# A change to a kernel

A Trainium2 kernel in Tile. Each change is traced through the code before it is run; then its result is given, and at the end why.

## The inputs

From the reference program:

~~~python
D_MODEL = 2048
BATCH = 1
SEQ = 1024
DEPTH = 1
D_MIX = D_MODEL
SB_HEADS = 8
SB_HEAD_DIM = 128
SB_WIDTH = SB_HEADS * SB_HEAD_DIM
DF_HEADS = 8
DF_QK_DIM = 64
DF_V_DIM = 2 * DF_QK_DIM
DF_WIDTH = DF_HEADS * DF_V_DIM
ROPE_DIM = DF_QK_DIM // 4
ROPE_THETA = 500000.0
PLE_DIM = 256
Q_BLOCK = 128
NORM_EPS = 1e-6
SUBLN_EPS = 1e-5
LAMBDA_STD = 0.1
IN_SIZES = (SB_WIDTH, SB_WIDTH, SB_WIDTH, SB_WIDTH,
            DF_HEADS * 2 * DF_QK_DIM, DF_HEADS * 2 * DF_QK_DIM,
            DF_WIDTH, DF_WIDTH)
IN_COLS = sum(IN_SIZES)
kernel_name = "hybrid_stickbreak_diffattn_ple"
_drawn_inputs = setup_inputs
def setup_inputs(seed: int = 0) -> dict:
    key = jax.random.key(seed)
    ks = jax.random.split(key, 16)
    f32 = jnp.float32
    nrm = lambda k, shape, scale: jax.random.normal(k, shape, f32) * scale
    return {
        "x": nrm(ks[0], (BATCH, SEQ, D_MODEL), 1.0),
        "p": nrm(ks[1], (DEPTH, BATCH, SEQ, PLE_DIM), 1.0),
        "norm_mix_g": 1.0 + nrm(ks[2], (DEPTH, D_MODEL), 0.02),
        "w_in": nrm(ks[3], (DEPTH, D_MODEL, IN_COLS), D_MODEL ** -0.5),
        "lambda_q1": nrm(ks[4], (DEPTH, DF_QK_DIM), LAMBDA_STD),
        "lambda_k1": nrm(ks[5], (DEPTH, DF_QK_DIM), LAMBDA_STD),
        "lambda_q2": nrm(ks[6], (DEPTH, DF_QK_DIM), LAMBDA_STD),
        "lambda_k2": nrm(ks[7], (DEPTH, DF_QK_DIM), LAMBDA_STD),
        "subln_g": 1.0 + nrm(ks[8], (DEPTH, DF_V_DIM), 0.02),
        "w_out": nrm(ks[9], (DEPTH, D_MIX, D_MODEL), D_MIX ** -0.5),
        "norm_ple_g": 1.0 + nrm(ks[10], (DEPTH, D_MODEL), 0.02),
        "w_ple_gate": nrm(ks[11], (DEPTH, D_MODEL, D_MODEL), D_MODEL ** -0.5),
        "w_ple_proj": nrm(ks[12], (DEPTH, PLE_DIM, D_MODEL), PLE_DIM ** -0.5),
        "norm_final_g": 1.0 + nrm(ks[13], (D_MODEL,), 0.02),
    }
def setup_inputs(seed=0):
    import zlib
    import numpy as np
    out = dict(_drawn_inputs(seed))
    spreads = {}
    factors = {'norm_mix_g': 3.93,
     'lambda_k1': 6.312,
     'lambda_q2': 6.707,
     'subln_g': 69.371,
     'norm_ple_g': 200.0,
     'norm_final_g': 21.283,
     'p': 3.172,
     'w_ple_gate': 4.517,
     'w_ple_proj': 3.175}
    for name, (base, spread) in spreads.items():
        noise = np.random.default_rng([zlib.crc32(name.encode()), seed]).standard_normal(out[name].shape)
        drawn = base * np.exp(spread * noise) if base else spread * noise
        out[name] = __import__('jax').numpy.asarray(drawn.astype(out[name].dtype))
    for name, factor in factors.items():
        out[name] = (out[name] * factor).astype(out[name].dtype)
    return out
~~~

## The kernel

This version passes the check below. Parts that the changes do not touch are left out, as marked.

~~~python
import math
from collections import deque
from contextlib import ExitStack
from functools import partial
import numpy as np
import concourse.bass as bass
import concourse.tile as tile
from concourse import mybir
from concourse import bacc as _bacc
from concourse.bass_utils import run_bass_kernel_spmd
F32 = mybir.dt.float32
F32R = mybir.dt.float32r
# ... lines 13 to 16 left out
P = 128
D = 2048
S = 1024
HALF = 512
NK = D // P
H = 8
# ... lines 23 to 25 left out
KT = [2 * pc + k2 + 8 * kh for pc in range(4) for k2 in range(2) for kh in range(2)]
# ... lines 27 to 42 left out
def _body(ctx, nc, tc, ap):
    PSUM = bass.MemoryType.PSUM
    const = ctx.enter_context(tc.tile_pool(name="const", bufs=1))
    xp = ctx.enter_context(tc.tile_pool(name="xp", bufs=1))
    wp = ctx.enter_context(tc.tile_pool(name="wp", bufs=2))
    ev = ctx.enter_context(tc.tile_pool(name="ev", bufs=1))
    pp = ctx.enter_context(tc.tile_pool(name="pp", bufs=2, space=PSUM))
    dram = ctx.enter_context(tc.tile_pool(name="dram", bufs=1, space=bass.MemoryType.DRAM))
    V, G, A, T = nc.vector, nc.gpsimd, nc.scalar, nc.tensor
    gvec = const.tile([P, 3, NK], F32, name="gvec", tag="gvec")
# ... lines 53 to 74 left out
        V.tensor_scalar(lam, lam, LAM0, None, op0=ALU.add)
    lastadd, lastx, lastw, lastsig = [None], [None], [None], [None]
    def rstd_from(ms, scale, eps_t, eps, out, t):
        A.activation(out, ms, AF.Ln, bias=eps_t[:, 0:1], scale=scale)
        A.activation(out, out, AF.Exp, scale=-0.5)
        V.scalar_tensor_tensor(t, ms, eps / scale, out, op0=ALU.add, op1=ALU.mult)
        V.scalar_tensor_tensor(t, t, -0.5 * scale, out, op0=ALU.mult, op1=ALU.mult)
        V.scalar_tensor_tensor(out, t, 1.5, out, op0=ALU.add, op1=ALU.mult)
    class SumSq:
        def __init__(self, pool, tag, bufs=1, sq=("sq", 2)):
# ... lines 85 to 88 left out
        def add(self, t, eng=G):
# ... lines 90 to 121 left out
    def wprep(wsrc, pc, by_halves=False, later=False):
        raw = wp.tile([P, 2, 2, 2, P], F32, name="wraw", tag="wraw", bufs=2)
        hi = wp.tile([P, 2, 2, 2, P], F32R, name="whi", tag="whi")
        lo = wp.tile([P, 2, 2, 2, P], F32R, name="wlo", tag="wlo")
        def split(o):
# ... lines 127 to 172 left out
    def unit(X, acc=None, mid=None):
        if acc is None:
            acc = [pp.tile([P, HALF], F32, name=f"acc{c}", tag="acc", bufs=2) for c in range(2)]
        for pc in range(4):
# ... lines 177 to 179 left out
            for c in range(2):
                for j in range(4):
                    k2, kh = j // 2, j % 2
                    xh, xl = X[pc * 2 + k2 + 8 * kh]
                    first = pc == 0 and j == 0
                    last = pc == 3 and j == 3
# ... lines 186 to 196 left out
    h_d = dram.tile([2, NK, P, HALF], F32, name="h_d", tag="h_d")
    part_d = dram.tile([8, P, HALF], F32, name="part_d", tag="part_d")
# ... lines 199 to 203 left out
    def mixed(half, hd, t):
        ph, second, i = (0 if hd >= H else 1), hd % H >= 4, hd % 4
        S1, S2, S3, S4 = [comb_d[ph, j, i] for j in range(4)]
# ... lines 207 to 222 left out
        G.dma_start(S2, t, accum_op=ALU.add)
        G.dma_start(S4, t, accum_op=ALU.add)
    def attention(at, pz, half, hd, q, qz, K, KL, VV, sg, vg):
# ... lines 226 to 261 left out
        def weights(rb, c):
# ... lines 263 to 265 left out
            if sb:
                def one():
                    pt = at.tile([P, S], F32, name="pt", tag="pt")
# ... lines 269 to 275 left out
                def two():
                    pt, bt = ws[rb]
# ... lines 278 to 355 left out
        def mix(pr, g):
# ... lines 357 to 360 left out
            for j in range(2):
                blk = 2 * (pr + g) + j
                vv = VV[blk // 4]
                last = blk == nb - 1
# ... lines 365 to 371 left out
                T.matmul(av, vv[:, 0, blk % 4, :], wl, start=False, stop=last)
            if not last:
# ... lines 374 to 378 left out
            def summed():
                V.reduce_sum(sm[:, 0, :], av4[:, 0:3, :].rearrange("p a b -> p b a"), axis=AX.X)
                if sb:
                    V.tensor_tensor(sg[:, ms_], av, sg[:, ms_], op=ALU.mult)
                    if pr == 1:
                        mixed(half, hd, sg)
# ... lines 385 to 387 left out
            def squared():
                sq = ev.tile([P, 2 * P], F32, name="sqv", tag="sm", bufs=5)
                A.activation(sq, av, AF.Square)
                V.scalar_tensor_tensor(sg[:, ms_], av, subg[:, 0:1], sg[:, ms_], op0=ALU.mult, op1=ALU.mult)
# ... lines 392 to 401 left out
        def norm(pr):
# ... lines 403 to 411 left out
            def step():
# ... lines 413 to 415 left out
                V.tensor_tensor(sg[:, ms_], sg[:, ms_], rs_, op=ALU.mult)
                if pr == 1:
                    mixed(half, hd, sg)
# ... lines 419 to 438 left out
        else:
            s0, s1, s2, t0 = [0, 2], [5, 8], [12, 15], 19
            last = t0 + gap * (n0 - 1)
            s3 = [last + 1, last + 5]
            ss = [s0, s1, s2, s3]
            t1 = s3[-1] + LATD[half]
            tv = s1[-1] + 2
        steps = [(t, partial(weights, rb, c)) for rb, ts in enumerate(ss) for c, t in enumerate(ts)]
        steps.append((tv, values))
        for pr, t, n in ((0, t0, n0), (1, t1, n1)):
            for g in range(n):
                if g:
                    steps.append((t + gap * g, partial(mix, pr, g - 1)))
                steps.append((t + gap * g, partial(turn, pr, g)))
            steps.append((t + gap * n + (2 if sb and half and pr else 0), partial(mix, pr, n - 1)))
            if not sb:
                steps.append((t + gap * n + (7 if tight else NORM_LAT), partial(norm, pr)))
        return steps
    with tc.tile_pool(name="at", bufs=2) as at, tc.tile_pool(name="pz", bufs=2, space=PSUM) as pz:
# ... lines 458 to 461 left out
        PLACE = {
            "A11": [("x", kt) for kt in KT[0:4]],
            "A12": [("x", kt) for kt in KT[4:8]],
            "S2": [("x", kt) for kt in KT[8:12]],
            "S4": [("x", kt) for kt in KT[12:16]],
            "S1": [("at", t) for t in ("q", "k", "k2", "v2")],
            "S3": [("at", t) for t in ("v", "pt", "pt", "q")],
            "A22": [("at", t) for t in ("k", "k2", "v2", "v")],
# ... lines 470 to 473 left out
            return ev.tile([P, HALF], F32, name="hc", tag="f", bufs=4)
        class Seven:
            def __init__(self, w, n):
                self.w = w
                self.units = [(ph, u) for ph in range(2) for u in range(n)]
                self.wq, self.XC, self.T = {}, {}, {}
                self.made, self.late, self.slot = [], 0, 0
# ... lines 481 to 487 stand in the diff
                    hi = xp.tile([P, HALF], F32R, name=f"c{nm}h", tag=f"xh{t}")
                    lo = xp.tile([P, HALF], F32R, name=f"c{nm}l", tag=f"xl{t}")
                    return hi, lo
                hl = at.tile([P, 2, HALF], F32R, name=f"c{nm}", tag=t, bufs=2)
                return hl[:, 0, :], hl[:, 1, :]
            def split(self, nm, i, hi, lo, gain=None, raw=None, apart=False):
                raw = lo.bitcast(F32) if raw is None else raw
# ... lines 495 to 504 left out
                if apart:
                    self.soon.append((self.slot + 1, low))
# ... lines 507 to 518 left out
            def load(self, u, parts=((0, slice(0, 4 * P)), (1, slice(0, 4 * P))), between=None):
# ... lines 520 to 522 left out
                for i, nm in enumerate(("A11", "A12")):
# ... lines 524 to 534 left out
            def begin(self):
# ... lines 536 to 539 left out
                for n, (ph, u) in enumerate(self.units):
                    for nm, fn in self.sources(n):
                        self.todo.append(((u, ph, nm), nm == "S4", fn, partial(self.wload, n + 2, 22) if nm == "S4" else None))
# ... lines 543 to 559 left out
            def sources(self, n):
# ... lines 561 to 574 left out
                own = [("A11", lambda: self.B[11]), ("A12", lambda: self.B[21])] if ph else []
                return own + [("S2", t2), ("S1", lambda: self.T["T1"]), ("S3", t3), ("S4", lambda: b22_), ("A22", t4)]
            def whigh(self):
                i = len(self.made)
                if i == len(self.todo):
                    return
                _, minus, fn, _ = self.todo[i]
                src = fn()
                pool, tag = WRING[i % len(WRING)]
                if pool == "wp":
                    t = wp.tile([P, 2, 4 * P], F32R, name="wpr", tag=tag)
                else:
                    t = at.tile([P, 2, 4 * P], F32R, name="wpr", tag=tag, bufs=BUFS.get(tag, 2))
                if minus:
                    A.activation(t[:, 0], src, AF.Copy, scale=-1.0)
                else:
                    A.copy(t[:, 0], src)
                self.made.append((src, t))
            def wlow(self):
                i = self.late
                if i == len(self.todo):
                    return
                self.late += 1
                key, minus, _, then = self.todo[i]
                src, t = self.made[i]
                self.made[i] = None
                if minus:
                    V.scalar_tensor_tensor(t[:, 1], src, -1.0, t[:, 0].bitcast(F32), op0=ALU.mult, op1=ALU.subtract)
                else:
                    V.tensor_tensor(t[:, 1], src, t[:, 0].bitcast(F32), op=ALU.subtract)
                self.wq[key] = t[:, 0], t[:, 1]
                if then:
                    then()
            def flush(self):
                while self.late < len(self.todo):
                    self.whigh()
                    self.wlow()
                while self.soon:
                    self.slot += 1
                    self.due()
            def due(self):
                fns = [fn for n, fn in self.soon if n <= self.slot]
                self.soon = [e for e in self.soon if e[0] > self.slot]
                for fn in fns:
# ... lines 619 to 626 stand in the diff
                self.due()
                for _ in range(3 if len(self.xq) > 8 and not self.calm else 2):
                    e = next((e for e in self.xq if e[0] <= self.slot), None)
                    if e:
                        self.xq.remove(e)
                        e[1]()
            def prod(self, u, ph, nm, o, start):
                self.product(u, ph, nm, o, start, tick=self.ticks and bool(side.q))
                if u == 7 and self.ended:
                    for k in range(4):
                        del self.XC[nm, k]
                self.after(u, ph, nm)
                self.step()
# ... lines 640 to 644 left out
        def xsrc(hf, kt):
            return ap["xT"][kt * P:(kt + 1) * P, hf * HALF:hf * HALF + HALF]
        def gcol(kt):
            return gvec[:, 0, kt:kt + 1]
# ... lines 649 to 653 left out
        def split1(c, i):
            nm = ("A11", "A12")[c]
            gv.split(nm, i, *gv.places(PLACE[nm][i], nm), gain=gcol(KX[0][i][c]), raw=raw1[i][:, c, :])
# ... lines 657 to 662 left out
        def combine(i):
            ka, kb = KX[0][i]
            (a2, b2), (a1, b1) = raw2[i], (raw1[i][:, 0, :], raw1[i][:, 1, :])
            def one():
                gv.split("A22", i, *gv.places(PLACE["A22"][i], "A22"), gain=gcol(kb), raw=b2)
# ... lines 668 to 673 left out
        def divide(nm, i):
            raw = {"S1": raw2[i][1], "S3": raw2[i][0], "S2": raw1[i][:, 0, :], "S4": raw1[i][:, 1, :]}[nm]
            gv.split(nm, i, *gv.places(PLACE[nm][i], nm), gain=gcol(KX[0][i][0]) if nm == "S3" else None, raw=raw)
        def vput(o, ph, hf, blk, u):
            G.dma_start((vg_d if ph else vghalf_d)[hf, blk, u], o)
# ... lines 679 to 694 left out
        V.tensor_scalar(gneg, gvec[:, 0, :], -1.0, None, op0=ALU.mult)
# ... lines 696 to 699 left out
        todo = deque([partial(split1, 1, i) for i in range(4)])
        todo.insert(2, partial(cast0, *parts[2]))
        todo.append(partial(cast1, *parts[2]))
        for i in range(4):
            todo.extend(combine(i))
            todo.extend(partial(divide, nm, i) for nm in (("S2", "S1", "S4") if i < 2 else ("S2", "S1")))
        todo.extend(partial(divide, "S3", i) for i in range(4))
# ... lines 707 to 711 left out
        for u in range(0, H, 2):
            aa = [pp.tile([P, HALF], F32, name="pa", tag="acc", bufs=2) for _ in range(2)]
            for i in range(2):
                gv.product(u + i, 0, "A11", aa[i], True)
                s1 = ftile()
                if u == 0:
                    some(3)
                A.copy(s1, aa[i])
                st_ = G.dma_start(vgpart_d[u + i], s1)
                if (u, i) == (2, 1):
                    with tc.issue_after(st_.ins):
                        G.dma_start(subg, ap["subg"])
                        G.dma_start(lamv, ap["lamv"])
                        G.dma_start(ident, ap["ident"])
                        G.dma_start(masks, ap["masks"])
                if u + 2 + i < H:
                    casts[u + 2 + i] = gv.load(u + 2 + i)[0]
                else:
                    s1s[i] = ev.tile([P, HALF], F32, name="s1", tag="sq", bufs=2)
# ... lines 731 to 736 left out
            for i in range(2):
                gv.product(u + i, 0, "A12", aa[i], False)
# ... lines 739 to 752 left out
                if u == H - 2:
                    for _ in range(2):
                        gv.whigh()
                        if len(gv.made) > 1:
                            gv.wlow()
# ... lines 758 to 810 left out
        def load_x1(i):
# ... lines 812 to 814 left out
            nc.sync.dma_start(lo.bitcast(F32), h_d[1, kt])
# ... lines 816 to 820 left out
        def after(u, ph, nm):
            if u < H - 1:
                return
            if ph == 0:
                gv.xq.extend((gv.slot + 2, load_x(nm, i)) for i in range(4))
            elif nm in ("S2", "S4"):
                gv.xq.extend((gv.slot + 2, load_x1(i + (4 if nm == "S4" else 0))) for i in range(4))
        gv.after = after
        prod = gv.prod
        def rest_of(st_, first):
            u, ph, b, c, s1, u2 = st_
            nm, o_, t, hf, blk = ("A22", b, s1, 0, 0) if first else ("S4", c, u2, 1, 1)
            prod(u, ph, nm, o_, False)
            o = ftile()
            V.tensor_tensor(o, o_, t, op=ALU.add)
            vput(o, ph, hf, blk, u)
        late = deque(partial(divide, "S4", i) for i in (2, 3))
        prev = None
        for ph in range(2):
            for u in range(H):
                last = ph == 1 and u == H - 1
# ... lines 842 to 846 left out
                s1 = s1s.pop(u) if early else ev.tile([P, HALF], F32, name="s1", tag="sq", bufs=2)
                if ph:
                    a = pp.tile([P, HALF], F32, name="pa", tag="acc", bufs=2)
                    prod(u, ph, "A11", a, True)
                    A.copy(s1, a)
                    if prev:
                        rest_of(prev, True)
                elif not early:
                    nc.sync.dma_start(s1, vgpart_d[u])
                if ph == 0 and u % 3 == 0:
                    b, c = [pp.tile([P, HALF], F32, name="pb", tag="acc", bufs=2) for _ in range(2)]
                else:
                    bc = pz.tile([P, 2, HALF], F32, name="pbc", tag="z")
                    b, c = bc[:, 0, :], bc[:, 1, :]
                prod(u, ph, "S2", b, True)
                u2 = at.tile([P, HALF], F32, name="u2", tag="sg", bufs=3)
                V.tensor_tensor(u2, b, s1, op=ALU.add)
# ... lines 864 to 867 left out
                def p2():
                    prod(u, ph, "A12", a, False)
                    o = ftile()
                    V.tensor_tensor(o, a, r[1, 0], op=ALU.add)
                    vput(o, ph, 1, 0, u)
                if ph:
                    rest_of(prev, False)
                    if not last:
                        p2()
                    prod(u, ph, "S1", c, True)
                else:
                    if prev:
                        rest_of(prev, True)
                    prod(u, ph, "S1", c, True)
                    if prev:
                        rest_of(prev, False)
                prod(u, ph, "S3", b, False)
                u3 = at.tile([P, HALF], F32, name="u3", tag="sg", bufs=3)
                V.tensor_tensor(u3, b, s1, op=ALU.add)
                if ph:
                    V.tensor_tensor(u3, u3, r[0, 1], op=ALU.add)
                o = ftile()
                V.tensor_tensor(o, c, u3, op=ALU.add)
                vput(o, ph, 0, 1, u)
                if ph:
                    V.tensor_tensor(s1, s1, r[0, 0], op=ALU.add)
                prev = u, ph, b, c, s1, u2
                if last:
                    p2()
                if ph:
                    gv.xq.extend((gv.slot + 3, fn) for fn in squares(u))
                    A.dma_start(h_d[1, KT[8 + u]], xsrc(1, KT[8 + u]))
                if ph == 0 and u < 4:
                    gv.xq.extend((gv.slot + 3, fn) for fn in visit(u))
                if ph == 0 and u in (4, 5, 6):
                    gv.xq.extend((gv.slot + 3, load_x(nm, i)) for i in ((0,), (1,), (2, 3))[u - 4] for nm in ("A11", "A12"))
# ... lines 904 to 907 left out
        for i in range(4):
            X1[KT[i]], X1[KT[4 + i]] = gv.XC["A11", i], gv.XC["A12", i]
# ... lines 910 to 913 left out
        def norms():
            t = ev.tile([P, HALF], F32, name="ssq", tag="ssq")
            for hf in (1, 0):
                ps = pp.tile([P, HALF], F32, name="ssps", tag="t")
                T.matmul(ps, ones, ssa[hf], start=True, stop=True)
                side.later(1 if hf else 3, partial(rstd_from, ps, 1.0 / NK, eps6, EPS, ssa[hf], t))
                rstds[hf] = ssa[hf]
# ... lines 921 to 924 left out
        def load_x0(kt):
            hi = xp.tile([P, HALF], F32R, name=f"xh{kt}", tag=f"xh{kt}")
            lo = xp.tile([P, HALF], F32R, name=f"xl{kt}", tag=f"xl{kt}")
            nc.sync.dma_start(lo.bitcast(F32), h_d[0, kt])
            def split():
# ... lines 930 to 932 left out
            return split
        op = Seven(lambda u, ph, k: ap["w_out"][u, ph, k], 8)
        tw_d = dram.tile([8, 2, P, 2, HALF], F32, name="tw_d", tag="tw_d")
# ... lines 936 to 938 left out
        SUMS = "S1", "S2", "S3", "S4"
        def load_operand(ph, nm, i, eng=nc.sync):
            hi, lo = op.places(PLACE[nm][i], nm)
            a, b = KA[ph][i]
            src = {"A11": mixed_d[1, a], "A12": mixed_d[1, b], "A22": mixed_d[0, b]}.get(nm)
            if src is None:
                src = comb_d[ph, SUMS.index(nm), i]
            eng.dma_start(lo.bitcast(F32), src)
# ... lines 947 to 955 stand in the diff
        def gate_operand(nm, i, eng):
            hi, lo = op.places(GPLACE[nm][i], "g" + nm)
            src = {"A11": h_d[1, i], "A12": h_d[1, i + 8], "A22": h_d[0, i + 8]}.get(nm)
            if src is None:
                src = hcomb_d[SUMS.index(nm), i]
            gain = {"A11": i, "A12": i + 8, "A22": i + 8, "S3": i}.get(nm)
            if gain is not None:
# ... lines 963 to 971 stand in the diff
        nsq = [0, 0, 0, 0]
        def add_squares(k, s):
            n = nsq[k]
            nsq[k] += 1
            G.dma_start(sq_d[k, n % 2], s, **(dict(accum_op=ALU.add) if n > 1 else {}))
        def row_squares(hf, o):
            n = nsq[3]
# ... lines 979 to 981 left out
            add_squares(2 * hf, t)
        def put(o, ph, hf, ch):
            if ph:
                G.dma_start(h_d[hf, ch], o)
                op.soon.append((op.slot + 1, partial(row_squares, hf, o)))
            else:
                G.dma_start(h_d[hf, ch], o, accum_op=ALU.add)
        def after(u, ph, nm):
            if u == 7 and ph == 0:
                op.xq.extend((op.slot + 2, load_operand(1, nm, i)) for i in range(4))
            elif u == 7:
                op.calm = True
                for e in NEXT.get(nm, ()):
                    gate_loads(*e)
        op.after = after
        op.extra = 8, 12
        prod, product, wload, xq = op.prod, op.product, op.wload, op.xq
# ... lines 999 to 1003 left out
        def weights_first(u, t0, t1):
            def load():
# ... lines 1006 to 1009 left out
                def cast(k):
                    if not hl:
                        hl.extend(wp.tile([P, 2, 4 * P], F32R, name=f"wf{nm}", tag=f"w{nm}") for nm in ("hi", "lo"))
                    hi, lo = hl
                    A.copy(hi[:, k], raw[:, k])
                    def low():
                        V.tensor_tensor(lo[:, k], raw[:, k], hi[:, k].bitcast(F32), op=ALU.subtract)
                        op.wq[u, 0, ("A11", "A12")[k]] = hi[:, k], lo[:, k]
                    side.later(1, low)
                side.add([(t1 - t0 + 1.5 * k, partial(cast, k)) for k in range(2)])
            side.add([(t0, load)])
        def last_steps():
            operands("A11", (8.5, 18), (8.6, 20), (9.5, 26), (9.6, 28))
            weights_first(0, 17.5, 24.5)
            operands("A12", (17.6, 29), (17.7, 31), (18.5, 35), (18.6, 37))
            weights_first(1, 24.6, 32.5)
            operands("S2", (25.5, 39), (25.6, 41), (29.5, 59), (29.6, 63))
# ... lines 1027 to 1030 left out
            operands("S4", (33.5, 67), (38.5, 70), (42.5, 73), (45.5, 75))
            operands("S1", (48.5, 67), (52.5, 69), (54.5, 72), (70.5, 81))
            operands("S3", (71.5, 84), (80.5, 89), (80.6, 91), (82.5, 94))
            operands("A22", (83.5, 98), (84.5, 101), (98.5, 108), (98.6, 110))
            side.add([(86.5, begun)])
            side.add([(92.5, op.whigh), (93.5, led), (94.5, led), (95.5, led)])
# ... lines 1037 to 1040 left out
        def led():
            op.whigh()
            op.wlow()
        for half in (1, 0):
# ... lines 1045 to 1047 left out
            G.dma_start(cs, ap["rope"][:, :, tsl])
            for hd in (ORDER0, ORDER1)[half]:
# ... lines 1050 to 1052 left out
                if half == 0 and hd == H + 1:
                    side.add([(1.6, partial(A.preload_act_table_set, "natural_log_exp_and_others"))])
                vg = []
                def load_vg(vg=vg, hd=hd, half=half):
                    for i in range(2):
                        vg.append(f32t(("vf", "gf")[i]))
# ... lines 1059 to 1062 left out
                if half == 1 and hd == ORDER1[-1]:
                    def swap(pc):
                        for i, kt in enumerate((pc * 2, pc * 2 + 8, pc * 2 + 1, pc * 2 + 9)):
                            side.add([(XLAT + 4 * i, load_x0(kt))])
                    side.add([(8 * pc + 7, partial(swap, pc)) for pc in range(4)])
                def store_k(hd=hd, qk=qk, half=half):
                    if half == 1:
                        G.dma_start(k_d[hd].rearrange("p (a b) -> p a b", a=2), qk[1][:, :, 0:HALF])
                        if hd >= H:
                            G.dma_start(kl_d[hd - H], qk["kl"][:, 0, :])
                def two_accs():
                    return [pp.tile([P, HALF], F32, name=f"acc{c}", tag="acc", bufs=2) for c in range(2)]
                sg = at.tile([P, HALF], F32, name="sg", tag="sg", bufs=3)
                fast = 0 < hd < H or (half == 0 and hd == H)
                def gate(sg=sg, vg=vg, fast=fast):
                    gf = vg[1]
                    if fast:
                        lastsig[0] = A.activation(sg, gf, AF.Sigmoid)
                    else:
                        A.activation(sg, gf, AF.Exp, scale=-1.0)
                        A.activation(sg, sg, AF.Ln, bias=1.0)
                        A.activation(sg, sg, AF.Exp, scale=-1.0)
                def gated(sg=sg, vg=vg):
                    V.tensor_tensor(sg, sg, vg[1], op=ALU.mult)
                acc = two_accs()
                if sb:
# ... lines 1089 to 1104 left out
                    side.add([(28, partial(taken, 0)), (31, partial(taken, 1))])
# ... lines 1106 to 1111 left out
                else:
                    def taken(c, acc=acc, qk=qk, rstd=rstd, store_k=store_k):
                        f, sw = f32t("qk"), f32t("sw")
                        if c == 0:
                            t = at.tile([P, 2, HALF], F32R, name="q", tag="q")
                            if nqz[0] % 8 < 2:
                                qzs[nqz[0] % 2] = at.tile([P, 2, HALF], F32R, name="qz", tag="qz")
                                G.memset(qzs[nqz[0] % 2].bitcast(F32), 0.0)
# ... lines 1120 to 1145 left out
                        steps = [lambda: V.stream_shuffle(sw, f, SWAP),
# ... lines 1147 to 1149 left out
                                 high, partial(low, 0), partial(low, 1)]
                        side.add(zip(ROPE[c], steps))
                    side.add([(28, partial(taken, 0)), (31, partial(taken, 1))])
                    unit(X, acc=acc)
                    vacc = two_accs()
                    def normed(i, vacc=vacc, vg=vg, rstd=rstd):
                        vg.append(f32t(("vf", "gf")[i]))
                        V.tensor_tensor(vg[i], vacc[i], rstd, op=ALU.mult)
                    side.add([(28, partial(normed, 0)), (31, partial(normed, 1)), (33, gate), (37, gated)])
# ... lines 1159 to 1162 left out
                if half == 0:
                    k2 = at.tile([P, 2, HALF], F32R, name="k2", tag="k2")
                    G.dma_start(k2.rearrange("p a b -> p (a b)"), k_d[hd])
                    if not sb:
                        G.dma_start(KL[:, 1, :], kl_d[hd - H])
                    v2 = at.tile([P, 2, 4, P], F32R, name="v2", tag="v2")
                    G.dma_start(v2.rearrange("p a b c -> p (a b c)"), v_d[hd])
                    K.append(k2)
                    VV.append(v2)
                side.add(attention(at, pz, half, hd, q, qz, K, KL, VV, sg, vg))
                if hd >= H:
                    for kt in (2 * (hd - H), 2 * (hd - H) + 1):
                        if half == 0 and kt in KT[8:]:
                            continue
                        with tc.issue_after(lastw[0].ins):
                            nc.sync.dma_start(h_d[1 - half, kt], xsrc(1 - half, kt))
        for u in range(0, 8, 2):
            for nm in ("A11", "A12"):
                if nm == "A11":
                    aa = []
                for i in range(2):
                    if nm == "A11":
                        aa.append(pp.tile([P, HALF], F32, name="pa", tag="acc", bufs=2))
                    product(u + i, 0, nm, aa[i], nm == "A11", tick=True)
                    o = ftile()
                    A.copy(o, aa[i])
                    if nm == "A12":
                        put(o, 0, 1, u + i)
                    else:
                        nc.sync.dma_start(part_d[u + i], o)
                        if u == 4:
                            s1s[i] = ev.tile([P, HALF], F32, name="s1", tag="sq", bufs=2)
                            nc.sync.dma_start(s1s[i], part_d[i])
        op.ticks = True
        gneg = ev.tile([P, NK], F32, name="gneg", tag="zm", bufs=1)
        V.tensor_scalar(gneg, gvec[:, 1, :], -1.0, None, op0=ALU.mult)
        def wg(u, ks, b):
            return ap["w_gate"][u, ks, b // 10 - 1][:, b % 10 - 1, :]
        raws = {}
        def first_load(u, nm):
            if u == 7 and nm == "A12":
                t = [at.tile([P, 4 * P], F32, name="wraw1", tag="awl") for _ in range(2)]
            elif u < 8:
                w = wp.tile([P, 2, 4 * P], F32, name="wraw", tag="wraw", bufs=2)
                t = [w[:, ks, :] for ks in range(2)]
            if u < 8:
                raws[u, nm] = t
                for ks in range(2):
                    nc.sync.dma_start(t[ks], wg(u, ks, 11 if nm == "A11" else 21))
            if u == 7 and nm == "A12" or u == 8 and nm == "A11":
# ... lines 1213 to 1216 left out
        def last_load(u, nm):
            if u < 8:
                w = wp.tile([P, 2, 4 * P], F32, name="wraw", tag="wraw", bufs=2)
                raws[u, nm] = [w[:, ks, :] for ks in range(2)]
                nc.sync.dma_start(w, tw_d[u, int(nm == "A22")])
        def second_load(u, ks, b):
            nc.sync.dma_start(raws[u % 2, ks, b], wg(u, ks, b))
        def second_hook(u, ks):
            if (u, ks) == (6, 1):
                last_load(0, "S3")
                last_load(0, "A22")
        def second_places():
            for n, (ks, b) in enumerate((ks, b) for ks in range(2) for b in (12, 11, 22, 21)):
                raws[1, ks, b] = xp.tile([P, 4 * P], F32, name="wraw3", tag=f"x{'hl'[n % 2]}{KT[n // 2]}")
                second_load(1, ks, b)
        def second_diffs(u, ks):
            b11, b12, b21, b22 = [raws[u % 2, ks, b] for b in (11, 12, 21, 22)]
            V.tensor_tensor(b11, b12, b11, op=ALU.subtract)
            t2 = at.tile([P, 4 * P], F32, name="T2", tag="awl")
            V.tensor_tensor(t2, b22, b11, op=ALU.subtract)
            V.tensor_tensor(b12, b12, b22, op=ALU.subtract)
            V.tensor_tensor(b21, b21, t2, op=ALU.subtract)
            if 1 <= u < 7:
# ... lines 1240 to 1247 stand in the diff
        for u in range(8):
            for nm in ("A11", "A12"):
                for ks in range(2):
                    gate_weights.append(((u, "g" + nm, ks), False, lambda u=u, nm=nm, ks=ks: raws[u, nm][ks],
                                         partial(first_load, u + 1, nm) if ks else None))
        for u in range(8):
            for nm in ("S2", "S1", "S4"):
                for ks in range(2):
                    fn = {"S2": partial(second_diffs, u, ks), "S1": lambda u=u, ks=ks: raws[u % 2, ks, 11], "S4": lambda u=u, ks=ks: raws[u % 2, ks, 22]}[nm]
                    gate_weights.append(((u, "g" + nm, ks), nm == "S4", fn, partial(second_hook, u, ks) if nm == "S4" else None))
        for u in range(8):
            for nm in ("S3", "A22"):
                for ks in range(2):
                    gate_weights.append(((u, "g" + nm, ks), False, lambda u=u, nm=nm, ks=ks: raws[u, nm][ks],
                                         partial(last_load, u + 1, nm) if ks else None))
        op.todo += gate_weights
        op.ended = {12: partial(first_load, 0, "A11"), 21: partial(first_load, 0, "A12")}
        prev = None
        def sums(u, hq, a2, b1):
            a1, b2 = hq[:, 0, :], hq[:, 1, :]
            ga, ma, gb, mb = [g[:, k:k + 1] for k in (u, u + 8) for g in (gvec[:, 1, :], gneg)]
            def store(nm, v):
                nc.sync.dma_start(hcomb_d[SUMS.index(nm), u], v)
            def one():
                A.activation(b2, b2, AF.Copy, scale=gb)
                V.scalar_tensor_tensor(b2, a2, ga, b2, op0=ALU.mult, op1=ALU.add)
                store("S1", b2)
                V.tensor_tensor(a2, a2, a1, op=ALU.subtract)
                store("S3", a2)
            def two():
                V.scalar_tensor_tensor(a1, a1, ma, b2, op0=ALU.mult, op1=ALU.add)
                store("S2", a1)
                V.scalar_tensor_tensor(b1, b1, mb, a1, op0=ALU.mult, op1=ALU.add)
                store("S4", b1)
            return one, two
        hrows = {}
        def rest_of(st_, first):
            u, ph, b, c, s1, u2, hq = st_
            nm, o_, t, hf, ch = ("A22", b, s1, 0, u) if first else ("S4", c, u2, 1, u + 8)
            prod(u, ph, nm, o_, False)
# ... lines 1288 to 1293 stand in the diff
                    lag = {6: 10, 7: 7}.get(u, 1)
                    op.soon.extend((op.slot + lag + i, fn) for i, fn in enumerate(sums(u, hq, hrows.pop((u, 0)), hrows.pop((u, 1)))))
        praws = []
        def embedding_load(half, tag):
            for k in range(2):
                praw = ev.tile([P, HALF], F32, name="praw", tag=tag, bufs=4)
                nc.sync.dma_start(praw, ap["pT"][k * P:(k + 1) * P, half * HALF:half * HALF + HALF])
                praws.append(praw)
# ... lines 1302 to 1328 left out
        for ph in range(2):
            for u in range(8):
                r = {}
                for e in ((1, u + 8), (1, u), (0, u + 8), (0, u)) if ph else ():
                    r[e] = ev.tile([P, HALF], F32, name="hr", tag="xt", bufs=4)
                    nc.sync.dma_start(r[e], h_d[e])
                early = ph == 0 and u in s1s
                s1 = s1s.pop(u) if early else ev.tile([P, HALF], F32, name="s1", tag="sq", bufs=2)
                if ph:
                    a = pp.tile([P, HALF], F32, name="pa", tag="acc", bufs=2)
                    prod(u, ph, "A11", a, True)
                    A.copy(s1, a)
                    if prev:
# ... lines 1342 to 1347 stand in the diff
                    bc = pz.tile([P, 2, HALF], F32, name="pbc", tag="z")
                    b, c = bc[:, 0, :], bc[:, 1, :]
                hq = at.tile([P, 2, HALF], F32, name="hq", tag="qz") if ph else None
                prod(u, ph, "S2", b, True)
                u2 = at.tile([P, HALF], F32, name="u2", tag="sg", bufs=3)
                V.tensor_tensor(u2, b, s1, op=ALU.add)
                if ph:
                    V.tensor_tensor(u2, u2, r[1, u + 8], op=ALU.add)
                def p2():
                    prod(u, ph, "A12", a, False)
                    V.tensor_tensor(hq[:, 0, :], a, r[1, u], op=ALU.add)
                    put(hq[:, 0, :], ph, 1, u)
# ... lines 1360 to 1378 stand in the diff
                if ph:
                    V.tensor_tensor(s1, s1, r[0, u], op=ALU.add)
                prev = u, ph, b, c, s1, u2, hq
                if ph == 0 and 1 <= u < 5:
                    for nm, i in (("A11", u - 1), ("A12", u - 1)):
                        xq.append((op.slot + 3, load_operand(1, nm, i, A)))
        rest_of(prev, True)
# ... lines 1386 to 1392 stand in the diff
                for k in range(4):
                    xh, xl = op.XC["g" + nm, 4 * ks + k]
                    w = slice(k * P, k * P + P)
                    T.matmul(o, wh[:, w], xh, start=start and ks + k == 0, stop=False, skip_group_check=True)
                    T.matmul(o, wh[:, w], xl, start=False, stop=False, skip_group_check=True)
                    T.matmul(o, wl[:, w], xh, start=False, stop=ks == 1 and k == 3, skip_group_check=True)
                if u == 7:
                    for e in GNEXT.get((nm, ks), ()):
                        gate_loads(*e)
                op.step()
        def norm(tiles):
# ... lines 1404 to 1411 left out
            def step():
                t = at.tile([P, HALF], F32, name="nt", tag="sg", bufs=3)
# ... lines 1414 to 1416 left out
            op.soon.extend([(op.slot + 1, roots), (op.slot + 2, step)])
        def load_sums(half, tags):
            r = []
            for i, (pool, tag, n) in enumerate(tags):
                r.append(pool.tile([P, HALF], F32, name="sums", tag=tag, bufs=n))
# ... lines 1422 to 1424 left out
        def load_hc(ch):
            if ch < 16:
                hc[ch] = ftile()
                nc.sync.dma_start(hc[ch], h_d[1, ch])
        def gating1(u, c, o, z):
            def gate():
                V.tensor_tensor(o, o, z, op=ALU.mult)
                V.tensor_tensor(hc[u + 8 * c], hc[u + 8 * c], o, op=ALU.add)
# ... lines 1433 to 1439 stand in the diff
        def p1(u):
            if u % 4 > 1:
                pa[u] = pz.tile([P, 2, HALF], F32, name="paz", tag="z")[:, 0, :]
            else:
                pa[u] = pp.tile([P, HALF], F32, name="pa", tag="acc", bufs=2)
# ... lines 1445 to 1451 stand in the diff
            z = pp.tile([P, HALF], F32, name="z", tag="t")
            ple(1, u, 0, z)
            plew_load(*((u + 2, 0) if u < 6 else (u - 6, 1)))
            o = at.tile([P, HALF], F32, name="o", tag="sg", bufs=3)
            V.tensor_tensor(o, pa[u], ssh[1], op=ALU.mult)
            gating1(u, 0, o, z)
            plew(*((u + 1, 0) if u < 7 else (0, 1)))
            load_hc(u + 2)
        p1(0)
        p1(1)
        p2(0)
        op.calm = False
# ... lines 1464 to 1470 stand in the diff
        embedding(1)
        plew_load(0, 0)
        plew_load(1, 0)
        p1(3)
# ... lines 1475 to 1486 stand in the diff
        gate1(3)
        for b in (12, 11, 22, 21):
            A.dma_start(raws[0, 0, b], wg(0, 0, b))
        p2(4)
        gate1(4)
        p1(6)
        p2(5)
        gate1(5)
        p1(7)
# ... lines 1496 to 1501 stand in the diff
        def p6(u):
            if u > 7:
                return
            w = ev.tile([P, HALF], F32, name="s1", tag="sq", bufs=2)
            nc.sync.dma_start(w, part_d[u])
            b = pp.tile([P, HALF], F32, name="pb", tag="acc", bufs=2)
            gprod(u, "S2", b, True)
            V.tensor_tensor(w, b, w, op=ALU.add)
            G.dma_start(q_d[u, 0], w)
            parts2[u] = pz.tile([P, 2, HALF], F32, name="pc", tag="z")[:, 0, :], w
        def p5(u):
            c, w = parts2[u]
            gprod(u, "S1", c, True)
            q2 = ftile()
            V.tensor_tensor(q2, c, w, op=ALU.add)
            G.dma_start(q_d[u, 1], q2)
        def p3(u):
            c, w = parts2.pop(u)
            gprod(u, "S4", c, False)
            z = pp.tile([P, HALF], F32, name="z", tag="t")
            ple(1, u, 1, z)
            o = at.tile([P, HALF], F32, name="o", tag="sg", bufs=3)
            V.tensor_tensor(o, c, w, op=ALU.add)
            V.tensor_tensor(o, o, ssh[1], op=ALU.mult)
            gating1(u, 1, o, z)
        p6(0)
        p5(0)
        for u in range(8):
# ... lines 1530 to 1534 left out
            if u == 6:
                gate_loads("S3", 0)
            if u == 7:
                embedding_load(0, "xt")
                plew_load(0, 1)
                plew_load(0, 0)
            p3(u)
            if u < 7:
                plew(u + 1, 1)
                p5(u + 1)
            if u == 6:
                norm(sums0)
                ssh[0] = sums0[0]
        hpair = {}
        HP = "k", "k2", "v2", "v", "q", "k", "k2", "v2"
        def load_h(u):
            if u < 8:
                hpair[u] = at.tile([P, 2, HALF], F32, name="h0", tag=HP[u], bufs=BUFS.get(HP[u], 2))
                nc.sync.dma_start(hpair[u], h_d[0].rearrange("(a k) p t -> k p a t", a=2)[u])
        def load_q(u):
            r = []
            for i in range(2):
                r.append(xp.tile([P, HALF], F32, name="qt", tag=f"x{'hl'[i]}{KT[4 + u % 4]}"))
                nc.sync.dma_start(r[i], q_d[u, i])
            return r
# ... lines 1560 to 1567 left out
        def final(ts, r, u):
            hp = hpair[u]
            if u >= 6:
                for c in range(2):
                    t = hp[:, c, ts]
                    V.scalar_tensor_tensor(t, t, gvec[:, 2, u + 8 * c:u + 8 * c + 1], r, op0=ALU.mult, op1=ALU.mult)
# ... lines 1574 to 1577 left out
        def final1(ch, u_):
            t = ftile()
            nc.sync.dma_start(t, h_d[1, ch])
            def fn():
                V.scalar_tensor_tensor(t, t, gvec[:, 2, ch:ch + 1], sums1[0], op0=ALU.mult, op1=ALU.mult)
                nc.sync.dma_start(ap["out"][ch * P:ch * P + P, HALF:], t)
            if u_ < 5:
                op.soon.append((op.slot + 3, fn))
            else:
                late.append(fn)
        late = deque()
        def gating0(u, c, o, z):
# ... lines 1590 to 1594 left out
            def squared():
                if u == 0 and c == 1:
                    A.activation(s2, t, AF.Square)
                else:
                    A.activation(o, t, AF.Square)
                    op.soon.append((op.slot + 1, lambda: V.tensor_tensor(s2, s2, o, op=ALU.add)))
                A.activation(t, t, AF.Copy, scale=gvec[:, 2, u + 8 * c:u + 8 * c + 1])
            op.soon.extend([(op.slot + 1, lambda: A.activation(o, o, AF.Sigmoid)), (op.slot + 2, gate), (op.slot + 3, squared)])
        zs, bs = {}, {}
        def begin(u):
            bs[u] = pp.tile([P, HALF], F32, name="pb", tag="acc", bufs=2)
            gprod(u, "S3", bs[u], True)
            q2 = qs[u][1]
            V.tensor_tensor(q2, bs[u], q2, op=ALU.add)
            zs[u] = pz.tile([P, 2, HALF], F32, name="ple", tag="z")[:, 0, :]
# ... lines 1610 to 1620 left out
        for u in range(6):
# ... lines 1622 to 1625 left out
            gprod(u, "A22", bs[u], False)
# ... lines 1627 to 1638 left out
            else:
                for ch in range(4 * u - 8, 4 * u - 4):
                    final1(ch, u)
# ... lines 1642 to 1644 left out
        W = {(u, nm, ks): op.wq.pop((u, "g" + nm, ks)) for u in (6, 7) for nm in ("S3", "A22") for ks in range(2)}
        z = {u: pz.tile([P, 2, HALF], F32, name="ple", tag="z") for u in (6, 7)}
# ... lines 1647 to 1649 left out
        def partly(u, nm, tq, between=None):
            if nm == "S3":
                b[u] = pp.tile([P, Q], F32, name="pbq", tag="acc", bufs=2)
            o, ts = b[u], TQ[tq]
            for ks in range(2):
                if ks and between:
                    between()
                wh, wl = W[u, nm, ks]
                for k in range(4):
                    xh, xl = op.XC["g" + nm, 4 * ks + k]
                    w = slice(k * P, k * P + P)
                    first = nm == "S3" and ks + k == 0
                    T.matmul(o, wh[:, w], xh[:, ts], start=first, stop=False, skip_group_check=True)
                    T.matmul(o, wh[:, w], xl[:, ts], start=False, stop=False, skip_group_check=True)
                    T.matmul(o, wl[:, w], xh[:, ts], start=False, stop=ks == 1 and k == 3, skip_group_check=True)
# ... lines 1665 to 1811 left out
~~~

## The check

Each version is built for the chip and then run in the instruction-level simulator with its race detector on. The run must end, and the outputs must be finite and agree with the reference within bounds. A version can fail by a data race, a semaphore race, a deadlock, NaN or inf, wrong values, a read of memory that it has not written, or a refusal by the build. The simulator fills memory that was never written with NaN and refuses most reads of bytes that still belong to an earlier tile. Tile gives a tile its slot at its first write; tiles of one tag take their slots in the order in which the code first writes them, while other ready work may be reordered; a deadlock over slots is found when the kernel is built.

## Change 1, to the kernel above

~~~diff
--- before.py
+++ after.py
@@ -481,7 +481,7 @@
                 self.xq = deque()
                 self.after = None
                 self.soon, self.ended, self.calm = [], {}, False
-                self.extra, self.ticks = (), False
+                self.extra, self.pause, self.ticks = (), (), False
             def places(self, place, nm):
                 where, t = place
                 if where == "x":
@@ -619,8 +619,9 @@
                     fn()
             def step(self):
                 self.slot += 1
-                self.whigh()
-                self.wlow()
+                if self.slot not in self.pause:
+                    self.whigh()
+                    self.wlow()
                 if self.slot in self.extra:
                     self.whigh()
                     self.wlow()
@@ -947,9 +948,9 @@
             return partial(op.split, nm, i, hi, lo, apart=ph > 0)
         XP = [("x", kt) for kt in KT]
         AT = [("at", t) for t in ("q", "k", "k2", "v2", "v", "pt", "pt", "q", "k", "k2", "v2", "v")]
-        GPLACE = {"A11": XP[0:4] + AT[0:4], "A12": XP[4:12], "S2": AT[4:12], "S1": XP[12:16] + AT[0:4], "S4": XP[4:12],
-                  "S3": XP[0:4] + AT[4:8], "A22": XP[12:16] + XP[8:12]}
-        NEXT = {"A11": [("A11", 0)], "A12": [("A12", 0)], "S1": [("A11", 4)]}
+        GPLACE = {"A11": XP[0:4] + AT[4:8], "A12": XP[4:12], "S2": AT[0:4] + AT[8:12], "S1": XP[12:16] + AT[4:8], "S4": XP[4:12],
+                  "S3": XP[0:4] + AT[0:4], "A22": XP[12:16] + XP[8:12]}
+        NEXT = {"A11": [("A11", 0, 4)], "S2": [("A12", 4, 3)], "A12": [("A12", 0, 4)], "S3": [("A11", 4, 3)], "S1": [("A11", 7, 1)]}
         GNEXT = {("A11", 1): [("S1", 4)], ("A12", 0): [("S4", 0)], ("A12", 1): [("S4", 4)],
                  ("S2", 1): [("S3", 4)], ("S1", 1): [("A22", 0)], ("S4", 1): [("A22", 4)]}
         ssh = {}
@@ -963,9 +964,9 @@
                 gain = gvec[:, 1, gain:gain + 1]
             eng.dma_start(lo.bitcast(F32), src)
             return partial(op.split, "g" + nm, i, hi, lo, gain, apart=True)
-        def gate_loads(nm, i0, eng=nc.sync):
-            e = [(op.slot + (3 if nm in ("A11", "A12") else 2), gate_operand(nm, i0 + j, eng)) for j in range(4)]
-            if (nm, i0) in (("A11", 4), ("A12", 4)):
+        def gate_loads(nm, i0, n=4, eng=nc.sync):
+            e = [(op.slot + (3 if nm in ("A11", "A12") else 2), gate_operand(nm, i0 + j, eng)) for j in range(n)]
+            if nm == "A11" and i0 > 3:
                 xq.extendleft(reversed(e))
             else:
                 xq.extend(e)
@@ -1240,8 +1241,9 @@
                 for b in (12, 11, 22, 21):
                     second_load(u + 1, ks, b)
             def store():
-                A.dma_start(tw_d[u, 0][:, ks, :], b12)
-                A.dma_start(tw_d[u, 1][:, ks, :], b21)
+                eng = A if u else G
+                eng.dma_start(tw_d[u, 0][:, ks, :], b12)
+                eng.dma_start(tw_d[u, 1][:, ks, :], b21)
             op.soon.append((op.slot + 1, store))
             return t2
         gate_weights = []
@@ -1288,6 +1290,9 @@
             o = ftile()
             V.tensor_tensor(o, o_, t, op=ALU.add)
             put(o, ph, hf, ch)
+            if (ph, hf, ch) == (1, 1, 15):
+                hi, lo = op.places(GPLACE["A12"][7], "gA12")
+                op.soon.append((op.slot + 1, partial(op.split, "gA12", 7, hi, lo, gvec[:, 1, 15:16], o, True)))
             if ph == 1:
                 hrows[u, hf] = o
                 if not first:
@@ -1342,6 +1347,7 @@
                         rest_of(prev, True)
                 elif not early:
                     nc.sync.dma_start(s1, part_d[u])
+                last = ph == 1 and u == 7
                 if ph == 0 and u % 3 == 0:
                     b, c = [pp.tile([P, HALF], F32, name="pb", tag="acc", bufs=2) for _ in range(2)]
                 else:
@@ -1360,19 +1366,27 @@
                 if ph:
                     if prev:
                         rest_of(prev, False)
-                    p2()
-                    prod(u, ph, "S1", c, True)
                 else:
                     if prev:
                         rest_of(prev, True)
                     prod(u, ph, "S1", c, True)
                     if prev:
                         rest_of(prev, False)
-                prod(u, ph, "S3", b, False)
-                u3 = at.tile([P, HALF], F32, name="u3", tag="sg", bufs=3)
-                V.tensor_tensor(u3, b, s1, op=ALU.add)
+                def p3():
+                    prod(u, ph, "S3", b, False)
+                    u3 = at.tile([P, HALF], F32, name="u3", tag="sg", bufs=3)
+                    V.tensor_tensor(u3, b, s1, op=ALU.add)
+                    if ph:
+                        V.tensor_tensor(u3, u3, r[0, u + 8], op=ALU.add)
+                    return u3
+                if last:
+                    u3 = p3()
+                    c = pz.tile([P, 2, HALF], F32, name="pc", tag="z")[:, 0, :]
                 if ph:
-                    V.tensor_tensor(u3, u3, r[0, u + 8], op=ALU.add)
+                    p2()
+                    prod(u, ph, "S1", c, True)
+                if not last:
+                    u3 = p3()
                 o = hq[:, 1, :] if ph else ftile()
                 V.tensor_tensor(o, c, u3, op=ALU.add)
                 put(o, ph, 0, u + 8)
@@ -1386,7 +1400,6 @@
         rest_of(prev, False)
         for b in (12, 11, 22, 21):
             raws[0, 0, b] = ev.tile([P, 4 * P], F32, name="wraw2", tag="xt", bufs=4)
-        gate_loads("A12", 4)
         def gprod(u, nm, o, start):
             for ks in range(2):
                 wh, wl = op.wq.pop((u, "g" + nm, ks))
@@ -1433,7 +1446,7 @@
             def squared():
                 t = hc.pop(u + 8 * c)
                 A.activation(o, t, AF.Square)
-                A.dma_start(h_d[1, u + 8 * c], t)
+                (G if c == 0 and u > 5 else A).dma_start(h_d[1, u + 8 * c], t)
                 add_squares(1, o)
             op.soon.extend([(op.slot + 1, lambda: A.activation(o, o, AF.Sigmoid)), (op.slot + 2, gate), (op.slot + 3, squared)])
         pa = {}
@@ -1445,7 +1458,7 @@
             gprod(u, "A11", pa[u], True)
             s1 = ev.tile([P, HALF], F32, name="s1", tag="sq", bufs=2)
             A.copy(s1, pa[u])
-            A.dma_start(part_d[u], s1)
+            (G if u == 7 else A).dma_start(part_d[u], s1)
         def p2(u):
             gprod(u, "A12", pa[u], False)
         def gate1(u):
@@ -1464,7 +1477,7 @@
         embedding_load(1, "f")
         sums2 = load_sums(2, ((ev, "rstd1", 1), (ev, "ssq", 1)))
         p1(2)
-        gate_loads("S2", 0, A)
+        gate_loads("S2", 0, eng=A)
         p2(1)
         norm(sums2)
         ssh[1] = sums2[0]
@@ -1475,12 +1488,12 @@
         load_hc(0)
         load_hc(1)
         plew(0, 0)
-        gate_loads("S2", 4, A)
+        gate_loads("S2", 4, eng=A)
         p2(2)
         gate1(0)
         p1(4)
         gate1(1)
-        gate_loads("S1", 0, A)
+        gate_loads("S1", 0, eng=A)
         p2(3)
         gate1(2)
         p1(5)
@@ -1496,6 +1509,8 @@
         second_places()
         p2(6)
         gate1(6)
+        op.pause = op.slot + 1, op.slot + 3
+        op.extra = op.slot + 14, op.slot + 20
         p2(7)
         gate1(7)
         parts2 = {}
~~~

### Trace

1. The diff in order.
 - `pause` is added to `Seven`; `step` skips `whigh`/`wlow` on those slots.
 - `GPLACE`: the `at` halves of A11, S1, S2 and S3 change tags. `NEXT` is re-timed with a count.
 - `gate_loads` gains `n`; callers pass `eng=A` by name.
 - `store` for u = 0 and some `h_d`/`part_d` stores move from the A queue to the G queue.
 - gA12[7] is split from the f-tile `o`, not reloaded from `h_d[1, 15]`.
 - In the last unit, S3 runs before A12 and S1, and `c` becomes a new `z` tile.
 - `op.pause` and `op.extra` are set before `p2(7)`.

2. Does the new product order ask for a weight not yet made? The printed items are 5 per unit in ph 0 and 7 in ph 1, 96 in all. The prelude does `whigh` plus three `led`, so `late` is 3; `extra = 8, 12` adds two. After p steps `late` is p + 5. The last unit starts at p = 38 + 49 = 87. S3 is item 40 + 49 + 4 = 93, now wanted at p = 91, when `late` is 96. It exists.

3. Could holding A12 and S1 longer starve the weight ring? Their position minus item index becomes 5 − 1 = 4 and 6 − 3 = 3 in the last unit. S4 in an ordinary ph 1 unit already has 10 − 5 = 5. Neither exceeds the depth the ring serves.

4. Is `c` legal in the last unit? `b, c = bc[:, 0, :], bc[:, 1, :]` is replaced for `c` only, after S3 and before S1. S1 starts the new tile with `start` True; S4 continues it through `prev`. The old second half is never written. The previous unit's S4 is consumed by `rest_of(prev, False)` beforehand. The operands keep their engines and shapes.

5. Are the gate operands ready for `p1(0)`? Let s0 be the slot at A11's `after` in the last unit. Loads become due at: A11[0:4] s0+3, A12[4:7] s0+5, A11[4:7] s0+7, A12[0:4] s0+8, A11[7] s0+9. Two are taken per step, with A11[4:] at the left. A11[7] is split in step s0+9 and its low part runs in step s0+10, which ends the first `ks` of `p1(0)`. The second `ks` comes after that.

6. Do those loads read finished rows? A11[7] reads `h_d[1, 7]`, put by `p2()` before S1. A12[4:7] reads rows 12 to 14, stored by earlier units: row 14 belongs to unit 6, whose S4 is `rest_of(prev, False)`. S2 of unit 7 runs its `after` before that call.

7. Step 6 needs care for row 14. `gate_loads("A12", 4, 3)` covers i = 4, 5, 6, so it reads `h_d[1, 12..14]`. Its DMA is traced inside S2's `after`, whereas `put(o, 1, 1, 14)` is traced in `rest_of(prev, False)` immediately afterwards. `gate_operand` itself calls `eng.dma_start(lo.bitcast(F32), src)`, and `gate_loads` calls `gate_operand(nm, i0 + j, eng)` while building its list. The load of row 14 therefore precedes its final store in program order.

8. What does that load see? In ph 0, `put(o, 0, 1, u)` and the S4 result with `ch = u + 8` accumulate into `h_d[1, ch]`; in ph 1 `u2` adds `r[1, u + 8]`, and `put` overwrites the row with the complete sum. For row 14, the load sees the input plus the ph 0 half and misses the ph 1 half. The tracker orders the later store after the load, so this is no race; gA12[6] is finite and wrong. A12 multiplies it for every u, so channels of the gate for the HALF of hf 1 are wrong. Row 13 was put during unit 6, so it is right. The old code called `gate_loads("A12", 4)` after both final `rest_of` calls.

9. Is gA12[7] right? `op.split`'s arguments match `nm, i, hi, lo, gain, raw, apart`; `o` holds the full row 15, and `sums` rewrites it only at lag 7 or later. Its place KT[11] was S2's. The special case covers row 15 alone, not row 14.

10. Does the pause break supply? Let T be 126 before `p2(7)`. `late` is 131 there, and 132 at p = 128, where S2 of u = 0 needs item 128. At p = 130, `late` is 133 against item 130. The lines of the loop that place `p6` are left out; the extras restore two items later.

11. Do the changed tags fit the final stage? `HP` is unchanged: k, k2 and v2 twice, v and q once. Formerly S3 held v, pt, pt, q, the exact complement of two slots per tag. S3[4:8] now holds q, k, k2, v2. `places` uses `bufs=2`, so `hpair[5]` (k), `hpair[6]` (k2) and `hpair[7]` (v2) are third tiles beside S3 and `hpair[0..2]`.

12. Which slot can `hpair[5]` take? `hpair[0]` is read in `final(ts, r, u)`. `r` comes in part from `s2`, to which `squared` adds u = 0 to 5, so unit 5's squares need `hpair[5]` first. That leaves S3's k slot, free only after the last `partly(7, "S3", tq)`. That matmul needs an `acc` slot of two, released by earlier partial products. Their evacuation feeds gating that waits for `hpair[5..7]` and holds its `o` tiles. The decisive evacuation lines, 1590–1594 and 1665–1811, are left out, so closure of the cycle is strongly suggested rather than fully displayed.

13. Weighing. The slot shortage of steps 11 and 12 would be met while the kernel is built, before any value exists. The stale row of steps 7 and 8 would show only at comparison. Eight `hpair` tiles and S3's four need k, k2 and v2 three times each against two slots, with the `hpair` tiles kept to the end. The forecast is a deadlock over slots, with wrong values the next candidate should the left-out lines allow the S3 products to drain first.

Verdict before the run: it deadlocks (chance of passing: 5 in 100).

### Result

The version deadlocked.

~~~text
DeadlockException: Deadlock detected!
Tile h0_21578 (needed by I-21579, InstDMACopy from kernel.py::1568) is waiting for a slot of tag 'k' of pool 'at' (bufs=2); all of that tag's slots are held by cgS3_21037, h0_21265.
Tile h0_21699 (needed by I-21700, InstDMACopy from kernel.py::1568) is waiting for a slot of tag 'k2' of pool 'at' (bufs=2); all of that tag's slots are held by cgS3_21039, h0_21267.
Tile h0_21826 (needed by I-21827, InstDMACopy from kernel.py::1568) is waiting for a slot of tag 'v2' of pool 'at' (bufs=2); all of that tag's slots are held by cgS3_21041, h0_21269.
Tile hc_22005 (needed by I-22006, InstDMACopy from kernel.py::1595) is waiting for a slot of tag 'f' of pool 'ev' (bufs=4); all of that tag's slots are held by hc_21953, hc_21955, hc_21957, hc_21959.
Tile pbq_22090 (needed by I-22091, InstMatmult from kernel.py::1677) is waiting for a slot of tag 'acc' of pool 'pp' (bufs=2); all of that tag's slots are held by pb_21836, pbq_22050.
If the tiles on a line above must be live at the same time, raise bufs= for their tag or give some of them another tag.
  line 1820, in kernel: with tile.TileContext(nc, schedule_with_timeline_sim=True) as tc:
~~~

## Trying a fix

Steps 11 and 12: h0_21578, h0_21699 and h0_21826 wait behind cgS3_21037, cgS3_21039 and cgS3_21041; hc and pbq likely follow. HP must name the eight slots left beside the new S3. Steps 7 and 8 hold too: row 14 must come from its finished tile.

~~~diff
--- before.py
+++ after.py
@@ -951,5 +951,5 @@
         GPLACE = {"A11": XP[0:4] + AT[4:8], "A12": XP[4:12], "S2": AT[0:4] + AT[8:12], "S1": XP[12:16] + AT[4:8], "S4": XP[4:12],
                   "S3": XP[0:4] + AT[0:4], "A22": XP[12:16] + XP[8:12]}
-        NEXT = {"A11": [("A11", 0, 4)], "S2": [("A12", 4, 3)], "A12": [("A12", 0, 4)], "S3": [("A11", 4, 3)], "S1": [("A11", 7, 1)]}
+        NEXT = {"A11": [("A11", 0, 4)], "S2": [("A12", 4, 2)], "A12": [("A12", 0, 4)], "S3": [("A11", 4, 3)], "S1": [("A11", 7, 1)]}
         GNEXT = {("A11", 1): [("S1", 4)], ("A12", 0): [("S4", 0)], ("A12", 1): [("S4", 4)],
                  ("S2", 1): [("S3", 4)], ("S1", 1): [("A22", 0)], ("S4", 1): [("A22", 4)]}
@@ -1291,7 +1291,7 @@
             V.tensor_tensor(o, o_, t, op=ALU.add)
             put(o, ph, hf, ch)
-            if (ph, hf, ch) == (1, 1, 15):
-                hi, lo = op.places(GPLACE["A12"][7], "gA12")
-                op.soon.append((op.slot + 1, partial(op.split, "gA12", 7, hi, lo, gvec[:, 1, 15:16], o, True)))
+            if (ph, hf) == (1, 1) and ch > 13:
+                hi, lo = op.places(GPLACE["A12"][ch - 8], "gA12")
+                op.soon.append((op.slot + 1, partial(op.split, "gA12", ch - 8, hi, lo, gvec[:, 1, ch:ch + 1], o, True)))
             if ph == 1:
                 hrows[u, hf] = o
@@ -1562,5 +1562,5 @@
                 ssh[0] = sums0[0]
         hpair = {}
-        HP = "k", "k2", "v2", "v", "q", "k", "k2", "v2"
+        HP = "k", "k2", "v2", "v", "v", "pt", "pt", "q"
         def load_h(u):
             if u < 8:
~~~

S2 leaves k, k2, v2 and v after S3's loads; S1 later leaves v, pt, pt and q. The new HP follows that order, so every at tag here fits two slots. Row 14 is split from its complete f tile, long before sums rewrites it at lag 10, into a place S2 has released. The remaining risks are a use of pt in the left-out ending and a second fault hidden until the simulation; both seem moderate. Chance of passing: 82 in 100.

The patched version passed the check.

The run confirms that the build finds slots and that the check passes; the patched version was not run on a chip. For the check, the new `HP` cures the shortage. The row 14 hunks were not tested alone, so neither their need nor their effect is proven. They give up the reload of gA12[6].

"row 14 must come from its finished tile" is false: a load traced after `rest_of(prev, False)`, as from the `"S3"` entry of `NEXT`, would serve. "sums rewrites it at lag 10" is false: `two` writes `b1` at lag 11. That hc and pbq follow was a guess at left-out lines.

## Why change 1 failed

The rule is that tiles of one tag live at the same time may not outnumber its slots, here two by `BUFS.get(HP[u], 2)` and the message. It comes from the code and the message. Before the change, S3's last four operands sat on v, pt, pt and q, so with the same `HP` every tag served exactly two of these twelve tiles.

On a chip. The build stops while the instructions are being ordered, so no program exists and nothing reaches a chip.

The trace in hindsight. The forecast of a deadlock was right, and steps 11 and 12 decided it.

Step 6 is false: "rows 12 to 14, stored by earlier units". Row 14 is put by `rest_of(prev, False)` inside unit 7, after S2, as step 7 corrects.

For step 13's "The stale row of steps 7 and 8 would show only at comparison" these two runs give no evidence: the first stopped in the build, and the patched version changed those lines together with `HP`. The printed order does put the load first, but whether the check would have caught its values these two runs do not show.

Step 12 rested on left-out lines for the evacuation and for where `r` comes from; the message confirms the `acc` wait, not those lines. The weight counts of steps 2, 3 and 10 recount correctly.

To carry over. When operands move to other tags of a shared pool, recount every later user of those tags, such as a tag list the change leaves alone, against the slots while both are live.
